# A change to a kernel

A Trainium2 kernel in raw Bass. Each change is traced through the code before it is run; then its result is given, and at the end why.

## The inputs

From the reference program:

~~~python
D_MODEL = 1024
BATCH = 1
SEQ = 128
DEPTH = 1
DEC_BATCH = 1
DEC_SEQ = 512
PAST_LEN = 256
GRID_W = 64
D_CONV = 512
CONV_K = 31
D_MLSTM = 512
N_HEADS = 4
HEAD_DIM = D_MLSTM // N_HEADS
CHUNK = 64
N_GROUPS = 4
EXPERTS_PER_GROUP = 4
N_EXPERTS = N_GROUPS * EXPERTS_PER_GROUP
TOP_K_IN_GROUP = 2
D_EXPERT = 256
N_ADA = 6
EPS = 1e-6
N_IN = 2 * D_CONV + 4 * D_MLSTM + 4 * N_HEADS + 2 * D_MODEL
kernel_name = 'hybrid_conv_mlstm_hmoe_diffusion_step'
_drawn_inputs = setup_inputs
def setup_inputs(seed: int = 0) -> dict:
    key = jax.random.key(seed)
    ks = jax.random.split(key, 32)
    nrm = lambda k, shape, s: jax.random.normal(k, shape, jnp.float32) * s
    D = D_MODEL
    f_bias = jnp.linspace(3.0, 6.0, N_HEADS, dtype=jnp.float32)
    gate_sel = jnp.array([0.0, 1.0], jnp.float32)[None, None, :, None]
    b_gates = nrm(ks[12], (DEPTH, 2, 2, N_HEADS), 0.1) + gate_sel * f_bias
    return {
        'x_prompt': nrm(ks[0], (BATCH, SEQ, D), 1.0),
        'x_sample': nrm(ks[1], (DEC_BATCH, DEC_SEQ, D), 1.0),
        'state_C': nrm(ks[2], (DEC_BATCH, DEPTH, 2, N_HEADS, HEAD_DIM, HEAD_DIM), 0.3),
        'state_n': nrm(ks[3], (DEC_BATCH, DEPTH, 2, N_HEADS, HEAD_DIM), 0.3),
        'state_m': nrm(ks[4], (DEC_BATCH, DEPTH, 2, N_HEADS), 0.5),
        'c': nrm(ks[5], (DEC_BATCH, D), 1.0),
        'c_ctx': nrm(ks[6], (D,), 1.0),
        'norm1_g': 1.0 + nrm(ks[7], (DEPTH, D), 0.05),
        'w_ada': nrm(ks[8], (DEPTH, D, N_ADA * D), 0.5 * D ** -0.5),
        'b_ada': nrm(ks[9], (DEPTH, N_ADA * D), 0.02),
        'w_in': nrm(ks[10], (DEPTH, D, N_IN), D ** -0.5),
        'b_in': nrm(ks[11], (DEPTH, N_IN), 0.02),
        'b_gates': b_gates,
        'w_dw': nrm(ks[13], (DEPTH, CONV_K, D_CONV), CONV_K ** -0.5),
        'b_dw': nrm(ks[14], (DEPTH, D_CONV), 0.02),
        'conv_ln_g': 1.0 + nrm(ks[15], (DEPTH, D_CONV), 0.05),
        'conv_ln_b': nrm(ks[16], (DEPTH, D_CONV), 0.02),
        'w_conv_out': nrm(ks[17], (DEPTH, D_CONV, D), D_CONV ** -0.5),
        'mlstm_hn_g': 1.0 + nrm(ks[18], (DEPTH, D_MLSTM), 0.05),
        'w_mlstm_out': nrm(ks[19], (DEPTH, D_MLSTM, D), D_MLSTM ** -0.5),
        'w_o': nrm(ks[20], (DEPTH, D, D), D ** -0.5),
        'norm2_g': 1.0 + nrm(ks[21], (DEPTH, D), 0.05),
        'w_rg': nrm(ks[22], (DEPTH, D, N_GROUPS), D ** -0.5),
        'b_rg': nrm(ks[23], (DEPTH, N_GROUPS), 0.01),
        'w_re': nrm(ks[24], (DEPTH, D, N_EXPERTS), D ** -0.5),
        'b_re': nrm(ks[25], (DEPTH, N_EXPERTS), 0.01),
        'w_e_gate': nrm(ks[26], (DEPTH, N_EXPERTS, D, D_EXPERT), D ** -0.5),
        'w_e_up': nrm(ks[27], (DEPTH, N_EXPERTS, D, D_EXPERT), D ** -0.5),
        'w_e_down': nrm(ks[28], (DEPTH, N_EXPERTS, D_EXPERT, D), D_EXPERT ** -0.5),
        'norm_final_g': 1.0 + nrm(ks[29], (D,), 0.05),
    }
def setup_inputs(seed=0):
    import zlib
    import numpy as np
    out = dict(_drawn_inputs(seed))
    spreads = {}
    factors = {'state_C': 8.0,
     'state_n': 8.0,
     'state_m': 8.0,
     'b_dw': 8.0,
     'conv_ln_g': 6.649,
     'conv_ln_b': 7.014,
     'mlstm_hn_g': 8.0,
     'norm2_g': 2.88,
     'b_rg': 8.0,
     'b_re': 7.197}
    for name, (base, spread) in spreads.items():
        noise = np.random.default_rng([zlib.crc32(name.encode()), seed]).standard_normal(out[name].shape)
        drawn = base * np.exp(spread * noise) if base else spread * noise
        out[name] = __import__('jax').numpy.asarray(drawn.astype(out[name].dtype))
    for name, factor in factors.items():
        out[name] = (out[name] * factor).astype(out[name].dtype)
    return out
~~~

## The kernel

This version passes the check below. Parts that the changes do not touch are left out, as marked.

~~~python
from contextlib import ExitStack
import concourse.bass as bass
from concourse import mybir
P = 128
D = 1024
KT = D // P
TP, TL = 128, 512
T = TP + TL
NT = T // P
HALF = T // 2
H, HD = 4, 128
DI = H * HD
# ... lines 13 to 22 left out
NE, GE, NG = 16, 4, 4
DE = 256
CAP = P
# ... lines 26 to 29 left out
NB = NE + OVER
NS = NB + NB % 2
# ... lines 32 to 44 left out
CH = 2048
RING = 4
NGRP, GRP = 4, 32
# ... lines 48 to 51 left out
QS = HD ** -0.5
# ... lines 53 to 57 left out
AX = mybir.AxisListType.X
MUL, ADD, SUB, MAX, MIN = ALU.mult, ALU.add, ALU.subtract, ALU.max, ALU.min
# ... lines 60 to 87 left out
UNITS = units()
# ... lines 89 to 115 left out
LOW_PARTS = 4
# ... lines 117 to 126 left out
def build(nc, a, out):
# ... lines 128 to 140 left out
    onesb = keep("onesb", [P, P], BF16)
# ... lines 142 to 152 left out
    rms = keep("rms", [P, 32])
# ... lines 154 to 220 left out
    x2 = place("x2", 0, [P, NT, D])
# ... lines 222 to 228 left out
    bsh = place("bsh", 68 * K, [P, 2, D])
    bsc = place("bsc", CV0, [P, 2, D])
# ... lines 231 to 233 left out
    rb = place("rb", R0 + 1536, [P, 20])
    iota = place("iota", R0 + 2 * K, [P, P])
    upper = place("upper", R0 + 2560, [P, P], BF16)
# ... lines 237 to 241 left out
    h2t = place("h2t", 130 * K, [P, 2, KT, P])
    RT, RU, RV = 123 * K, 117 * K + 256, R0 + 3 * K + 352
    wrs = place("wrs", RT, [P, 2, KT, GRP])
    chosen = place("chosen", RT + 2048, [P, 2, NT, NE])
    tq = place("tq", RT + 2688, [P, 2, NT, NE + 1])
    ovm = place("ovm", RT + 3392, [P, 2, NT, NE])
    picks = place("picks", RT + 4032, [P, NT, NE], BF16)
    picksum = place("picksum", RT + 4192, [P, NE], BF16)
    lead = place("lead", RU, [P, 3 * 5, GE, GE])
    rank = place("rank", RU + 960, [P, 3, 5, GE])
    tq2 = place("tq2", RU + 1216, [P, 2, 3, NE])
    lgc = place("lgc", RU + 1600, [P, 2, 20])
# ... lines 254 to 257 left out
    slotn = place("slotn", RV + 256, [P, 2, NT])
# ... lines 259 to 262 left out
    ovs = place("ovs", RV + 736, [P, NE + 2])
    extra = place("extra", RV + 832, [P, NE])
# ... lines 265 to 269 left out
    oav = place("oav", 60 * K, [P, 2, NT, P], F32R)
    r1 = place("r1", 92 * K, [P, 20, NT * NE])
    oa = place("oa", 65 * K, [P, 2, NT, P], BF16)
    obh = place("obh", 101600, [P, 2, NT, NS], F32R)
# ... lines 274 to 276 left out
    wslot = place("wslot", CV0 + 7 * K + 128, [P, NS])
    orow = place("orow", 98 * K + 512, [P, NS - NE, NE])
    h2 = place("h2", 20 * K, [P, NT, D])
# ... lines 280 to 313 left out
    psum = top.enter_context(nc.psum_tensor("psum", [P, 8, 512], F32))
# ... lines 315 to 330 left out
    act_step = sem("act_step")
# ... lines 332 to 343 left out
    gsum_done = sem("gsum_done")
# ... lines 345 to 365 left out
    lgt_pe, lgt_done = sem("lgt_pe"), sem("lgt_done")
    x2_in, x2_done = sem("x2_in"), sem("x2_done")
    wo_done, wo_free = sem("wo_done"), sem("wo_free")
    h2_ss, h2_inv, h2_rstd, h2_dve, h2_pe, h2_ev, lg_done = (
        sem(n) for n in ("h2_ss", "h2_inv", "h2_rstd", "h2_dve", "h2_pe", "h2_ev", "lg_done"))
    h2_st = sem("h2_st")
    rt_x, rt_exp, rt_pe = sem("rt_x"), sem("rt_exp"), sem("rt_pe")
    x2_left, X2_LEFT = gate_abs, 1
    cols_in, COLS_IN = gate_in, 16 * 8 + 32
    wrs_done, WRS_DONE = zeroed, 3
# ... lines 376 to 384 stand in the diff
    xg_in = [sem(f"xg_in{i}") for i in range(2)]
    xt_done, x_hi, x_lo = sem("xt_done"), sem("x_hi"), sem("x_lo")
    gu_done, sil_done, act_done, at_done, a_hi, a_lo = (
# ... lines 388 to 399 left out
    def wsrc(kind, i):
        if kind == "mod":
            block, half = divmod(i, 2)
# ... lines 403 to 453 left out
            mm = pe.matmul(dst, lh, rl, start=False, stop=(k == len(terms) - 1))
        return mm
    def load_mod(eng, j, dst, landed):
# ... lines 457 to 466 stand in the diff
        act.wait_ge(h2_pe, 2 * t + q + 1)
        act.activation(h2t[:, t % 2, 4 * q:4 * q + 4, :],
                       psum[:, 5 + q, :].rearrange("p (k n) -> p k n", k=4), ACT.Copy).then_inc(h2_ev, 1)
    def logits_out(act, t):
        act.wait_ge(lgt_pe, t + 1)
        act.activation(lgt[:, t, :], psum[:, 4, 0:P], ACT.Copy).then_inc(lgt_done, 1)
    def scaled_logits(dve, then, t0, t1):
        for t in range(t0, t1):
            dve.wait_ge(h2_rstd, t + 1)
            ins = dve.scalar_tensor_tensor(out=lg[:, t, :], in0=psum[:, 7, LG_AT[t]:LG_AT[t] + 20],
                                           scalar=rms[:, 24 + t:25 + t], in1=lgc[:, min(t, 1), :], op0=MUL, op1=ADD)
        then(ins)
    def choose(dve, then, t0, t1):
        n = t1 - t0
        sets = lg[:, t0:t1, :].rearrange("p t (s e) -> p (t s) e", e=GE)
        ahead = lead[:, 0:5 * n, :, :]
        wide = [P, 5 * n, GE, GE]
        then(dve.tensor_tensor(ahead, sets.unsqueeze(2).to_broadcast(wide), sets.unsqueeze(3).to_broadcast(wide), SUB))
        flat_sets = lead[:, 0:5 * n, :, :].rearrange("p a i j -> p a (i j)")
        then(dve.tensor_tensor(flat_sets, flat_sets,
                               tau[:, :, :].rearrange("p i j -> p (i j)").unsqueeze(1).to_broadcast([P, 5 * n, GE * GE]),
                               ALU.is_gt))
        then(dve.tensor_reduce(rank[:, 0:n, :, :].rearrange("p t s e -> p (t s) e"), ahead, AX, ADD))
        then(dve.tensor_scalar(ghot[:, 0:n, :], rank[:, 0:n, 0, :], 0.0, None, ALU.is_equal))
        for i in range(2):
            ins = dve.scalar_tensor_tensor(out=chosen[:, i, t0:t1, :].rearrange("p t (g e) -> p t g e", g=NG),
                                           in0=rank[:, 0:n, 1:5, :], scalar=float(i),
                                           in1=ghot[:, 0:n, :].unsqueeze(3).to_broadcast([P, n, NG, GE]),
                                           op0=ALU.is_equal, op1=MUL)
        then(ins)
    def experts_chosen(dve, then, t0, t1):
        n = t1 - t0
        for i in range(2):
            ins = dve.tensor_tensor(tq2[:, i, 0:n, :], chosen[:, i, t0:t1, :],
                                    iota[:, 0:NE].unsqueeze(1).to_broadcast([P, n, NE]), MUL)
        then(ins)
        then(dve.tensor_reduce(expert_of[:, :, t0:t1], tq2[:, :, 0:n, :], AX, ADD))
    def positions(dve, then, t0, t1, at, beside=((), (), (), ())):
        n = t1 - t0
        counted = psum[:, 7, at:at + n * NE].rearrange("p (t e) -> p t e", t=n)
        for i in range(2):
            dve.tensor_tensor(tq[:, i, t0:t1, 0:NE], chosen[:, i, t0:t1, :], counted, MUL)
        for one in beside[0]:
            one()
        for i in range(2):
            ins = dve.scalar_tensor_tensor(out=ovm[:, i, t0:t1, :], in0=counted, scalar=float(CAP),
                                           in1=chosen[:, i, t0:t1, :], op0=ALU.is_ge, op1=MUL)
        then(ins)
        mine = lambda t: t[:, :, t0:t1]
        for one in beside[1]:
            one()
        then(dve.tensor_reduce(mine(possel), tq[:, :, t0:t1, 0:NE], AX, ADD))
        for one in beside[2]:
            one()
        then(dve.tensor_scalar(mine(blocks), mine(possel), 1.0 / CAP, -(CAP - 1.0) / (2 * CAP), MUL, ADD))
        for one in beside[3]:
            one()
        then(dve.tensor_scalar(mine(blocks), mine(blocks), ROUND, -ROUND, ADD, ADD))
        dve.tensor_tensor(tq[:, :, t0:t1, NE], mine(blocks), mine(expert_of), ADD)
        then(dve.scalar_tensor_tensor(out=mine(place_in), in0=mine(blocks), scalar=-float(CAP), in1=mine(possel),
                                      op0=MUL, op1=ADD))
    def places_of(dve, t):
        for i in range(2):
            ins = dve.tensor_scalar(oav[:, i, t, :], iota[:, :], place_in[:, i, t:t + 1], tokval[:, t:t + 1],
# ... lines 531 to 537 stand in the diff
        def over_sum():
            dve.tensor_reduce(ovs[:, 1:NE + 1], ovx[:, :, :], AX, ADD)
        def over_scan():
            dve.tensor_tensor_scan(extra[:, :], ovs[:, 0:NE], drift[:, :], 0.0, ADD, ADD)
        def over_picked():
# ... lines 543 to 557 stand in the diff
    def group_terms(dve, then):
        gl = lg[:, :, 0:NG]
        top = r1[:, 2, 0:NT]
        then(dve.tensor_reduce(top, gl, AX, MAX))
        dve.tensor_tensor(rexp[0], gl, top.unsqueeze(2).to_broadcast([P, NT, NG]), SUB).then_inc(rt_x, 1)
    def expert_terms(dve, then):
        apart = r1[:, 3, 0:NT * NE].rearrange("p (t e) -> p t e", t=NT)
        then(dve.tensor_tensor(apart, chosen[:, 1, :, :], chosen[:, 0, :, :], SUB))
        then(dve.tensor_tensor(apart, apart, lg[:, :, NG:20], MUL))
        dve.tensor_reduce(r1[:, 1, 0:NT], apart, AX, ADD).then_inc(rt_x, 1)
    def slot_weights(dve, then):
        col = lambda n: r1[:, n, 0:NT]
        dve.wait_ge(rt_exp, 2)
        then(dve.tensor_reduce(col(7), rexp[0], AX, ADD))
        then(dve.reciprocal(col(7), col(7)))
        then(dve.tensor_scalar(col(8), r1[:, 1, 0:NT], 1.0, None, ADD))
        then(dve.reciprocal(col(8), col(8)))
        then(dve.tensor_tensor(wgt[:, 0, :], col(7), col(8), MUL))
        then(dve.tensor_tensor(wgt[:, 1, :], wgt[:, 0, :], r1[:, 1, 0:NT], MUL))
        both = wgt[:, :, :].rearrange("p i t -> p (i t)")
        then(dve.tensor_copy(w3[:, 0, :], both))
        then(dve.tensor_tensor(wfrac[:, :], both, w3[:, 0, :], SUB))
        then(dve.tensor_copy(w3[:, 1, :], wfrac[:, :]))
        then(dve.tensor_tensor(w3[:, 2, :], wfrac[:, :], w3[:, 1, :], SUB))
        dve.tensor_tensor(oa[:, :, :, :].rearrange("p i t n -> p (i t) n"), iota[:, :].unsqueeze(1).to_broadcast([P, 2 * NT, P]),
                          place_in[:, :, :].rearrange("p i t -> p (i t)").unsqueeze(2).to_broadcast([P, 2 * NT, P]), ALU.is_equal)
        hot = obh[:, :, :, :].rearrange("p i t n -> p (i t) n").bitcast(F32)
# ... lines 585 to 596 stand in the diff
        then(dve.tensor_tensor(orow[:, :, :], iota[:, 0:NS - NE].unsqueeze(2).to_broadcast([P, NS - NE, NE]),
                               incl.unsqueeze(1).to_broadcast([P, NS - NE, NE]), ALU.is_ge))
        then(dve.tensor_reduce(over_e, orow[:, :, :], AX, ADD))
        then(dve.tensor_scalar(over_e, over_e, float(NE - 1), None, MIN))
        dve.tensor_copy(expert_i[:, 0:NE], iota[:, 0:NE])
        dve.tensor_copy(expert_i[:, NE:NS], over_e)
        odds, pairs = r1[:, 18, 0:(OVER - 1) // 2], r1[:, 18, 8:9]
        then(dve.tensor_scalar(odds, iota[:, 1:OVER - 1:2], incl[:, NE - 1:NE], None, ALU.is_lt))
        then(dve.tensor_reduce(pairs, odds, AX, ADD))
        first_late, beyond = r1[:, 18, 9:10], pair_of(7)
        then(dve.tensor_scalar(first_late, pairs, 2.0 * CAP, float((NE + 1 - LATE) * CAP), MUL, ADD))
        then(dve.tensor_scalar(beyond, pair_of(6), first_late, None, ALU.is_ge))
        then(dve.scalar_tensor_tensor(out=beyond, in0=beyond, scalar=float(ZERO_ROW), in1=pair_of(6), op0=MUL, op1=MAX))
        dve.tensor_copy(row_i[:, :, :].rearrange("p t i -> p i t"), beyond)
        dve.tensor_copy(pairs_i[:, :], pairs).then_inc(tables, 1)
# ... lines 612 to 614 left out
    def buffer(b, s):
        return (0, 2, 1)[b % 3] if isinstance(b, int) and b < THREE_UNTIL else s
    def loads(b, s, u):
        return b // 3 + 1 if isinstance(b, int) and b < THREE_UNTIL else u + 1 - FEWER
# ... lines 619 to 623 left out
        return third_l[:, :, :] if n == 2 else w_l[:, 2 * n:2 * n + 2, :]
    def pair_slots(p):
        return (2 * p + 1, 1, p), (2 * p + 2, 0, p + 1)
# ... lines 627 to 642 stand in the diff
        pool.wait_ge(h2_st, 16 * NT)
        pool.wait_ge(slots, 1)
        def carry(n, ap):
# ... lines 646 to 694 left out
    def _(sp):
        def gate_inputs():
            sp.wait_ge(consts, 14)
            sp.dma_start(y_d[ZERO_ROW:ZERO_ROW + 1, :].rearrange("o (a b) -> o a b", b=P // 2),
                         mask[0:1, 0, :].bitcast(F32).unsqueeze(1).to_broadcast([1, 2 * D // P, P // 2])).then_inc(h2_st, 16)
# ... lines 700 to 706 left out
        def late_rows():
# ... lines 708 to 723 left out
            sp.dma_start(rb[:, 0:NG], a["b_rg"][0:1, :].to_broadcast([P, NG])).then_inc(late_in, 16)
            sp.dma_start(rb[:, NG:20], a["b_re"][0:1, :].to_broadcast([P, NE])).then_inc(late_in, 16)
# ... lines 726 to 751 left out
        def gate_up(b, s, pick):
            n = buffer(b, s)
            for c, name in enumerate(("w_e_gate", "w_e_up")):
# ... lines 755 to 759 left out
                else:
                    sp.wait_ge(gu_done, b - 2 if isinstance(b, int) and b <= THREE_UNTIL + 1 else b - 1)
# ... lines 762 to 854 left out
    def _(pe):
        def turn(dst, src, n=P):
            return pe.transpose(dst, src, ident[0:n, 0:n])
# ... lines 858 to 861 left out
        def keep_clock(bank, n):
            for _ in range(n):
                pe.matmul(psum[:, bank, :], identb[:, :], onesb[:, :].unsqueeze(1).to_broadcast([P, 4, P]),
                          start=True, stop=True)
# ... lines 866 to 1112 left out
        for half in range(2):
            g = UNIT_AT["wc", half]
            low_ready(g + 1)
            for m in range(4):
                for br in range(2):
# ... lines 1118 to 1124 left out
                    for k in range(4):
                        if half == 0 and m == 0:
                            pe.wait_ge(b_lo, 4 * br + k + 1)
                        cols = slice(k * 512 + m * P, k * 512 + (m + 1) * P)
                        hi, lo = w_h[:, slot, cols], w_l[:, slot, cols]
# ... lines 1130 to 1134 left out
        def turn_x2(t, q):
            if q:
                pe.wait_ge(x2_done, t + 1)
            else:
                pe.wait_ge(x2_left, X2_LEFT + t + 1)
# ... lines 1140 to 1147 stand in the diff
            if t:
                pe.wait_ge(lgt_done, t)
            for k in ks:
                rows = slice(GRP * (k % NGRP), GRP * (k % NGRP + 1))
                mm = pe.matmul(psum[rows, 4, 0:P], wrs[:, min(t, 1), k, :], h2t[:, t % 2, k, :], start=(k < NGRP),
                               stop=(k >= len(ks) - NGRP))
            mm.then_inc(lgt_pe, 1)
        def shift_terms():
            pe.wait_ge(wrs_done, WRS_DONE)
            for k in range(KT):
                rows = slice(GRP * (k % NGRP), GRP * (k % NGRP + 1))
                mm = pe.matmul(psum[rows, 7, SHIFT:SHIFT + 2], wr[:, k, :], shc[:, :, k], start=(k < NGRP),
                               stop=(k >= KT - NGRP))
            mm.then_inc(shift_pe, 1)
        def shift_rows():
            pe.wait_ge(shift_ev, SHIFT_EV)
            for v in range(2):
                mm = pe.matmul(psum[:, 7, SHIFT + 4 + 20 * v:SHIFT + 24 + 20 * v], shp[:, v:v + 1].to_broadcast([P, P]),
                               pick[:, 0:20], start=True, stop=True)
            mm.then_inc(shift_pe, 1)
        def token_logits(t, stop=True):
            pe.wait_ge(lgt_done, t + 1)
# ... lines 1170 to 1188 stand in the diff
            first = UNIT_AT["wo", 2 * half] % RING
            for t in range(NT):
                n = NT * half + t
# ... lines 1192 to 1195 left out
                for k in range(KT):
                    if n == 0:
                        pe.wait_ge(m_lo, k + 1)
                    l_hi, l_lo = mh[:, k, t * P:(t + 1) * P], ml[:, k, t * P:(t + 1) * P]
                    w_hi, w_lo = (w[:, first:first + 2, k * 256:(k + 1) * 256] for w in (w_h, w_l))
# ... lines 1201 to 1221 stand in the diff
        logits(4, range(4))
        def gate2_products(n):
            pe.wait_ge(gate2_unit_in[n], 32)
            pe.wait_ge(wo_free, 9 + n // 2)
# ... lines 1226 to 1231 stand in the diff
            mm = pe.matmul(psum[0:GRP, n // 2, (n % 2) * 256:(n % 2 + 1) * 256], ident[0:2, 0:GRP],
                           g2bias[:, n * 256:(n + 1) * 256], start=False, stop=True)
# ... lines 1234 to 1243 stand in the diff
        gate2_products(1)
# ... lines 1245 to 1253 stand in the diff
            pe.wait_ge(xg_in[s], 16 * u + 16)
            for q in range(2):
                if not (isinstance(b, int) and b == 0):
                    pe.wait_ge(x_lo, 2 * b + q - 1)
                for k in range(4):
                    mm = turn(psum[:, 2 + q, k * P:(k + 1) * P], xg[:, s, 4 * q + k:D:KT])
# ... lines 1260 to 1267 left out
        def down(s, b, first=False, last=False):
            wh, wl = down_h[:, s, :], down_l[buffer(b, s)][:, :]
            cols = lambda w, j, q: w[:, j * D + q * 512:j * D + (q + 1) * 512]
# ... lines 1271 to 1283 left out
        def row_weights():
# ... lines 1285 to 1288 left out
            mm.then_inc(rt_pe, 1)
# ... lines 1290 to 1334 left out
        def add_rows(t, late, q, start=False, stop=False):
            cols = slice(q * 512, (q + 1) * 512)
# ... lines 1337 to 1375 left out
    def _(act):
        def raw_hi(g):
# ... lines 1378 to 1380 left out
            act.activation(w_h[:, g % RING, :], w_raw[:, g % RING, :], ACT.Copy).then_inc(hi_done, 1)
# ... lines 1382 to 1495 left out
        def evacuate(tile, kind, i):
# ... lines 1497 to 1557 left out
            elif kind == "q":
                act.wait_ge(u_done, CT)
                act.activation(halves(qt[:, i, :]), pair(tile), ACT.Identity, bias=bqs[:, i:i + 1],
                               scale=QS).then_inc(z_free, 1)
# ... lines 1562 to 1565 left out
            elif kind == "o":
# ... lines 1567 to 1569 left out
                for h in ((), (0, 1), (2, 3), ())[i]:
                    act.wait_ge(hn_pe, h + 1)
                    act.activation(hmt[:, h, :], head_psum(h), ACT.Copy,
                                   scale=vcol[:, V_HN + h:V_HN + h + 1]).then_inc(hmt_done, 1)
                if i == 3:
                    act.activation(sga[:, :, :], sga[:, :, :], ACT.Sigmoid).then_inc(sga_done, 1)
            elif kind == "gmb":
# ... lines 1577 to 1584 left out
                if i == 3:
                    act.wait_ge(ln_inv, 1)
                    act.activation(lnr[:, :], lnr[:, :], ACT.Sqrt).then_inc(ln_rstd, 1)
                    for c in range(CT):
                        act.wait_ge(ln_norm, c + 1)
                        act.activation(conv[:, accp(c), 0:YW], conv[:, accp(c), 0:YW], ACT.Silu,
                                       bias=vcol[:, V_LB + c:V_LB + c + 1], scale=vcol[:, V_LG + c:V_LG + c + 1]).then_inc(ln_y, 1)
        def mod_out(block):
# ... lines 1593 to 1595 left out
            act.activation(modrow8[:, :], psum[:, block % 2, :], ACT.Copy).then_inc(z_free, 1)
        def mod_cols(block):
            act.wait_ge(tiny_done, block + 1)
            act.activation(mods[:, block, :], psum[:, block % 2, 0:8], ACT.Copy).then_inc(mods_in, 1)
        def first_half(part):
            cols = slice(part * (CH // 2), (part + 1) * (CH // 2))
            raw_landed(act, NRAW_ADA)
            chunk_used(act, 0)
            act.activation(w_h[:, NRAW_ADA % RING, cols], w_raw[:, NRAW_ADA % RING, cols],
                           ACT.Copy).then_inc(hi_done if part else hi_part, 1)
        def input_high(k):
            act.wait_ge(h_mod, k + 1)
            act.activation(hh[:, k, :], xt[:, k, :], ACT.Copy).then_inc(h_hi, 1)
# ... lines 1609 to 1633 left out
        for g, (kind, i) in enumerate(UNITS):
# ... lines 1635 to 1648 left out
            if kind == "wc":
                for m in range(4 * i, 4 * i + 4):
                    act.wait_ge(m_sum, m + 1)
                    act.activation(mh[:, m, :], mrg[:, m % 2, 0, :], ACT.Copy).then_inc(m_hi, 1)
                if i == 1:
                    act.wait_ge(ab_done, 16)
                    for t in range(NT):
                        src = a["x_prompt"][0] if t == 0 else a["x_sample"][0, (t - 1) * P:t * P, :]
                        act.dma_start(x2[:, t, :], src).then_inc(x2_in, 16)
        def w_hi(s, b, u, c):
            n = buffer(b, s)
            landed = 16 * loads(b, s, u)
            if c == 2:
                act.wait_ge(down_in[n], landed + 16 * (n == 2))
                act.activation(down_h[:, s, :], down_raw[n][:, :], ACT.Copy).then_inc(d_hi, 1)
            else:
# ... lines 1665 to 1668 left out
                act.activation(w_h[:, 2 * s + c, :], raw_of(b, s, c), ACT.Copy).then_inc(e_hi, 1)
        def squares(t, cols, at):
            act.activation(hsqr[:, cols], x2[:, t, cols], ACT.Square, accum_out=rms[:, at:at + 1]).then_inc(h2_ss, 1)
# ... lines 1672 to 1686 stand in the diff
            for q in range(2):
                x2_out(act, t, q)
            if t == 3:
                x2_out(act, NT - 1, 0)
            if t == 0:
# ... lines 1692 to 1705 stand in the diff
        gate2_rows(0)
        for c in range(2):
            w_hi(0, 0, 0, c)
# ... lines 1709 to 1713 left out
        act.activation(rms[:, 31:32], ones[:, 0:1], ACT.Silu)
        def gate2_out(v):
            act.wait_ge(z_done, len(TILES) + 5 + v)
            for q in range(2):
                ins = act.activation(bg2[:, v, q * 512:(q + 1) * 512], psum[:, GATE_ROWS[v][q], :], ACT.Copy)
            ins.then_inc(z_free, 1)
        def x_high(s, b, q, first=False):
# ... lines 1721 to 1723 left out
            act.activation(xh[:, s, 4 * q:4 * q + 4, :], psum[:, 2 + q, :].rearrange("p (k n) -> p k n", k=4),
                           ACT.Copy).then_inc(x_hi, 1)
        def a_high(b, first=False):
# ... lines 1727 to 1729 left out
            act.activation(ah[:, :, :], psum[:, 4, 0:DE].rearrange("p (j n) -> p j n", j=2), ACT.Copy).then_inc(a_hi, 1)
        def y_left(s, j, b, first=False):
# ... lines 1732 to 1734 left out
            act.activation(yy[:, s, 0:512], psum[:, 5, :], ACT.Copy).then_inc(y_act, 1)
        def late_high(late, b):
            act.wait_ge(e_used, b + 1)
            for q in range(2):
                act.activation(y_hi[late][:, q * 512:(q + 1) * 512], psum[:, 5 + q, :], ACT.Copy).then_inc(y_act, 1)
# ... lines 1740 to 1748 left out
        def slot(b, s, u, last=False):
            early = b if isinstance(b, int) else 2
# ... lines 1751 to 1782 left out
        for t in range(NT):
            act.wait_ge(f_sum, t + 1)
            act.activation(fsq[:, :], yo[:, t, :], ACT.Square, accum_out=rms[:, t:t + 1]).then_inc(f_ss, 1)
            act.wait_ge(f_inv, t + 1)
            act.activation(rms[:, 8 + t:9 + t], rms[:, 8 + t:9 + t], ACT.Sqrt).then_inc(f_rstd, 1)
# ... lines 1788 to 1792 left out
    def _(dve):
        steps = [0]
        def then(ins):
            steps[0] += 1
            ins.then_inc(dve_step, 1)
            dve.wait_ge(dve_step, steps[0])
        dve.memset(cs[:, :, :], 0.0).then_inc(zeroed, 1)
        dve.wait_ge(consts, 2)
        dve.tensor_reduce(pick[:, :], ident[:, :].rearrange("p (j v) -> p v j", j=NGRP), AX, ADD).then_inc(pick_done, 1)
# ... lines 1802 to 1807 left out
        dve.reciprocal(rms[:, 8:8 + NT], rms[:, 8:8 + NT]).then_inc(x_inv, 1)
        dve.wait_ge(x_rstd, 1)
        for t in range(NT):
            dve.tensor_scalar(x5[:, t, :], x5[:, t, :], rms[:, 8 + t:9 + t], None, MUL).then_inc(x_scaled, 1)
# ... lines 1812 to 1821 left out
        def modulate(k):
            for v, cols in ((0, slice(0, TP)), (1, slice(TP, T))):
                ins = dve.tensor_scalar(xt[:, k, cols], xt[:, k, cols], sc1[:, k, v:v + 1], sh1[:, k, v:v + 1], MUL, ADD)
            ins.then_inc(h_mod, 1)
# ... lines 1826 to 1863 left out
        def conv_taps(*taps_of):
            for n in range(max(last - first for _, first, last in taps_of)):
                for c, first, last in taps_of:
# ... lines 1867 to 1873 left out
                    if k == 0:
                        if c:
                            dve.wait_ge(conv_step, left_psum[c - 1])
                        ins = dve.tensor_scalar(after, src, w, vcol[:, V_BDW + c:V_BDW + c + 1], MUL, ADD)
                    else:
                        dve.wait_ge(conv_step, last_tap[c])
                        ins = dve.scalar_tensor_tensor(out=after, in0=src, scalar=w, in1=before, op0=MUL, op1=ADD)
# ... lines 1881 to 1904 left out
        then(dve.scalar_tensor_tensor(out=gz[0:64, 1, :], in0=gz[0:64, 1, :], scalar=0.0, in1=gz[0:64, 2, :], op0=MIN,
                                      op1=SUB))
# ... lines 1907 to 1944 left out
        def weigh(n):
# ... lines 1946 to 1953 left out
            if i < NT - 1:
                ins = dve.tensor_scalar(kw[:, n % 2, :], ktok[:, h, c, :], wt[:, n % 2, last:last + 1], None, MUL)
            ins.then_inc(p_done, 1)
        def low_part(j, part):
            g = LOW_BY_DVE[j]
            cols = slice(part * (CH // LOW_PARTS), (part + 1) * (CH // LOW_PARTS))
# ... lines 1960 to 1968 left out
        for n in range(NSTEP):
# ... lines 1970 to 1999 left out
            if i == NT - 1:
# ... lines 2001 to 2008 left out
                else:
                    for t in range(NT):
                        ins = dve.scalar_tensor_tensor(out=ktok[:, h, t, :], in0=num[:, t, 0:HD], scalar=dn[:, 2, t:t + 1],
# ... lines 2012 to 2020 left out
        dve.tensor_tensor(heads, heads, hrs[:, 1, :].unsqueeze(2).to_broadcast([P, H * NT, HD]), MUL).then_inc(hn_scaled, 1)
# ... lines 2022 to 2114 left out
        def add_mixed(n):
            half, t = n // NT, n % NT
            v, cols = min(t, 1), slice(half * 512, (half + 1) * 512)
            dve.wait_ge(wo_done, n + 1)
            dve.tensor_tensor(tmp[:, n % 2, :], psum[:, wo_bank(n), :], bg1[:, v, cols], MUL).then_inc(wo_free, 1)
            dve.wait_ge(wo_free, n + 1)
            ins = dve.tensor_tensor(x2[:, t, cols], x2[:, t, cols], tmp[:, n % 2, :], ADD)
            ins.then_inc(x2_done if half else x2_left, 1)
# ... lines 2123 to 2130 left out
        for v in range(2):
            ins = dve.tensor_tensor(wrs[:, v, :, :], wr[:, :, :], scol[:, v, :].unsqueeze(2).to_broadcast([P, KT, GRP]), MUL)
        ins.then_inc(wrs_done, 1)
        def x2_inverse(t):
            dve.wait_ge(h2_ss, SQUARED[t])
            first_part = float(D * EPS) if t < NT - 1 else rms[:, 22:23]
            second_part = None if t < NT - 1 else float(D * EPS)
# ... lines 2138 to 2178 stand in the diff
            dve.wait_ge(x_hi, 2 * b + q + 1)
            dve.tensor_tensor(xl[:, s, 4 * q:4 * q + 4, :], psum[:, 2 + q, :].rearrange("p (k n) -> p k n", k=4),
                              xh[:, s, 4 * q:4 * q + 4, :].bitcast(F32), SUB).then_inc(x_lo, 1)
# ... lines 2182 to 2184 left out
                              SUB).then_inc(a_lo, 1)
        def y_right(s, j, b, first=False):
            dve.wait_ge(e_used, b + 1)
# ... lines 2188 to 2199 stand in the diff
            then(ins)
            for j in range(LATE):
                ins = dve.scalar_tensor_tensor(out=tokrel[:, j, :], in0=iota[:, 0:NT], scalar=-float(P),
                                               in1=tokf[:, j:j + 1].to_broadcast([P, NT]), op0=MUL, op1=ADD)
            then(ins)
            for j in range(LATE):
                ins = dve.tensor_tensor(onehot[j][:, :, :], iota[:, :].unsqueeze(1).to_broadcast([P, NT, P]),
                                        tokrel[:, j, :].unsqueeze(2).to_broadcast([P, NT, P]), ALU.is_equal)
            ins.then_inc(hots, 1)
        def late_low_rows(late, b, base):
            for q in range(2):
                cols = slice(q * 512, (q + 1) * 512)
# ... lines 2212 to 2214 left out
        def slot(b, s, u, last=False):
            early = b if isinstance(b, int) else 2
# ... lines 2217 to 2225 left out
            if early > 0:
                dve.wait_ge(at_done, b)
            weight = wslot[:, b:b + 1] if isinstance(b, int) else wslot[:, bass.ds(b, 1)]
            dve.scalar_tensor_tensor(out=act_[:, :], in0=psum[:, s, DE:2 * DE], scalar=weight, in1=sil[:, :],
# ... lines 2230 to 2235 stand in the diff
                y_right(1 - s, u - 1 + s, b - 1, early == 1)
        for b in range(LOOP_AT):
            slot(b, b % 2, b // 2)
        pairs = pair_count(dve)
        with dve.Fori(LOOP_AT // 2, pairs - 1) as p:
            for one in pair_slots(p):
                slot(*one)
# ... lines 2243 to 2262 left out
        for t in range(NT + 1):
# ... lines 2264 to 2268 left out
            if t:
                dve.wait_ge(f_ss, t)
                then(dve.tensor_scalar(rms[:, 7 + t:8 + t], rms[:, t - 1:t], 1.0 / D, EPS, MUL, ADD))
                dve.reciprocal(rms[:, 7 + t:8 + t], rms[:, 7 + t:8 + t]).then_inc(f_inv, 1)
            if t < NT:
                dve.wait_ge(f_gated, t + 1)
                dve.tensor_tensor(yo[:, t, :], yo[:, t, :], x2[:, t, :], ADD).then_inc(f_sum, 1)
# ... lines 2276 to 2298 left out
~~~

## The check

Each version is built for the chip and then run in the instruction-level simulator with its race detector on. The run must end, and the outputs must be finite and agree with the reference within bounds. A version can fail by a data race, a semaphore race, a deadlock, NaN or inf, wrong values, a read of memory that it has not written, or a refusal by the build. The simulator fills memory that was never written with NaN and refuses most reads of bytes that still belong to an earlier tile. The race detector takes semaphore waits and drains, with what follows from them, as order. Queue order serves between TensorE's matmuls and transposes, except in the row-tile case below; on another engine it does not order a compute instruction's write after an earlier compute instruction's read, whatever the distance. It also counts as data races, when nothing orders them, two engines on one PSUM bank and 32-partition quadrant, reads included; two matmuls from different row tiles of one tiling mode into one bank and quadrant; and two Pool instructions in which different Q7 cores both read or both write the same 16 partitions, the cores being counted from each operand's start partition. A wait on an engine's compute instruction covers its earlier compute instructions. Most reads of SBUF or PSUM bytes last written under another tensor's name are refused, padding included.

## Change 1, to the kernel above

~~~diff
--- before.py
+++ after.py
@@ -376,9 +376,8 @@
     lgc_done, LGC_DONE = zeroed, 4
     shift_pe, SHIFT_PE = tiny_done, NRAW_ADA // 2
     shift_ev, SHIFT_EV = cs_done, 2
-    h2_evd, H2_EVD = gsum_done, 2
     h2_half, H2_HALF = consts, 17
-    h2_scaled, H2_SCALED = act_step, 1
+    h2_evd, H2_EVD = gsum_done, 1
     picked, hots, slots, tables = sem("picked"), sem("hots"), sem("slots"), sem("tables")
     e_hi, e_lo, d_hi, d_lo, e_used = (sem(n) for n in ("e_hi", "e_lo", "d_hi", "d_lo", "e_used"))
     slot_set = sem("slot_set")
@@ -457,10 +456,11 @@
         for v in range(2):
             eng.dma_start(dst[:, v, :], mod2_d[v:v + 1, j * D:(j + 1) * D].to_broadcast([P, D])).then_inc(landed, 16)
     LG_AT = (0, 20, 40, 64, 84)
-    COUNTS, LATE_COUNTS = 160, 208
+    ROUTED = 2
+    COUNTS, LATE_COUNTS = 160, 160 + ROUTED * NE
     SHIFT = 112
     GATE_ROWS = ((5, 7), (1, 4))
-    SQUARED = (1, 2, 3, 5, 6)
+    SQUARED = (1, 3, 4, 5, 6)
     def x2_out(act, t, q):
         if t >= 2:
             act.wait_ge(lgt_pe, t - 1)
@@ -531,7 +531,7 @@
                                     ALU.is_equal, MUL)
         return ins
     def last_positions(dve, then):
-        totals = psum[:, 7, LATE_COUNTS + 2 * NE:LATE_COUNTS + 3 * NE]
+        totals = psum[:, 7, LATE_COUNTS + (NT - ROUTED) * NE:LATE_COUNTS + (NT - ROUTED + 1) * NE]
         def over():
             dve.tensor_tensor(ovx[:, :, :], totals.unsqueeze(2).to_broadcast([P, NE, 4]),
                               limits[:, :].unsqueeze(1).to_broadcast([P, NE, 4]), ALU.is_gt)
@@ -543,15 +543,14 @@
             both = lambda t: t.rearrange("p i t e -> p (i t) e")
             dve.tensor_tensor(both(tq[:, :, :, 0:NE]), both(ovm[:, :, :, :]),
                               extra[:, :].unsqueeze(1).to_broadcast([P, 2 * NT, NE]), MUL)
-        positions(dve, then, 3, NT, LATE_COUNTS, ((over,), (over_sum,), (over_scan,), (over_picked,)))
-        dve.tensor_reduce(slotn[:, :, :], tq[:, :, :, :], AX, ADD)
-        for t in range(3, NT):
-            ins = places_of(dve, t)
-        then(ins)
+        positions(dve, then, ROUTED, NT, LATE_COUNTS, ((over,), (over_sum,), (over_scan,), (over_picked,)))
+        then(dve.tensor_reduce(slotn[:, :, :], tq[:, :, :, :], AX, ADD))
         dve.tensor_tensor(obh[:, :, :, :].rearrange("p i t n -> p (i t) n"),
                           iota[:, 0:NS].unsqueeze(1).to_broadcast([P, 2 * NT, NS]),
                           slotn[:, :, :].rearrange("p i t -> p (i t)").unsqueeze(2).to_broadcast([P, 2 * NT, NS]),
                           ALU.is_equal).then_inc(hots, 1)
+        for t in range(ROUTED, NT):
+            places_of(dve, t).then_inc(picked, 1)
     def slot_table(dve):
         dve.wait_ge(rt_pe, 3)
         dve.tensor_scalar(slot_i[:, :], psum[:, 6, 0:NS], float(EMPTY * P), None, ADD).then_inc(slots, 1)
@@ -585,12 +584,13 @@
         for k in range(3):
             ins = dve.tensor_tensor(obw[:, k, :, :], hot, w3[:, k, :].unsqueeze(2).to_broadcast([P, 2 * NT, NS]), MUL)
         ins.then_inc(hots, 1)
+    def weight_table(dve, then):
+        dve.wait_ge(rt_pe, 4)
+        then(dve.tensor_reduce(wslot[:, :], psum[:, 6, 4 * NS:7 * NS].rearrange("p (k n) -> p n k", k=3), AX, ADD))
     def late_tables(dve, then):
         pair_of = lambda n: r1[:, n, 0:2 * NT].rearrange("p (i t) -> p i t", i=2)
         incl = r1[:, 10, 0:NE]
-        dve.wait_ge(rt_pe, 4)
-        dve.tensor_tensor(incl, extra[:, :], ovs[:, 1:NE + 1], ADD)
-        then(dve.tensor_reduce(wslot[:, :], psum[:, 6, 4 * NS:7 * NS].rearrange("p (k n) -> p n k", k=3), AX, ADD))
+        then(dve.tensor_tensor(incl, extra[:, :], ovs[:, 1:NE + 1], ADD))
         dve.scalar_tensor_tensor(out=incl, in0=incl, scalar=-(NE - 1.0), in1=iota[:, 0:NE], op0=ADD, op1=ADD)
         then(dve.scalar_tensor_tensor(out=pair_of(6), in0=slotn[:, :, :], scalar=float(CAP), in1=place_in[:, :, :], op0=MUL, op1=ADD))
         over_e = r1[:, 17, 0:NS - NE]
@@ -627,16 +627,11 @@
     def experts_pool(pool):
         pool.wait_ge(mod_in, 16 * 6)
         for t in range(NT):
-            v = min(t, 1)
-            left = 0
-            if t == NT - 1:
-                left = 512
-                pool.wait_ge(x2_left, X2_LEFT + NT)
-                pool.tensor_tensor(h2[:, t, 0:left], x2[:, t, 0:left], bsc[:, v, 0:left], MUL)
+            pool.wait_ge(x2_left, X2_LEFT + t + 1)
+            pool.tensor_tensor(h2[:, t, 0:512], x2[:, t, 0:512], bsc[:, min(t, 1), 0:512], MUL).then_inc(h2_half, 1)
+        for t in range(ROUTED):
             pool.wait_ge(x2_done, t + 1)
-            pool.tensor_tensor(h2[:, t, left:D], x2[:, t, left:D], bsc[:, v, left:D], MUL).then_inc(h2_half, 1)
-            pool.wait_ge(h2_scaled, H2_SCALED + t + 1)
-            pool.tensor_tensor(h2[:, t, :], h2[:, t, :], bsh[:, v, :], ADD).then_inc(h2_dve, 1)
+            pool.tensor_tensor(h2[:, t, 512:D], x2[:, t, 512:D], bsc[:, min(t, 1), 512:D], MUL).then_inc(h2_half, 1)
         pool.wait_ge(h2_dve, NT)
         pool.dma_start(h2_d[(NT - 1) * P:NT * P, :], h2[:, NT - 1, :]).then_inc(h2_last_st, 16)
         pool.wait_ge(h2_last_st, 16)
@@ -1140,8 +1135,7 @@
             if t:
                 pe.wait_ge(h2_ev, 2 * t + q - 1)
             for k in range(4):
-                bank = 5 if t == NT - 1 and k >= 2 else 5 + q
-                mm = turn(psum[:, bank, k * P:(k + 1) * P], x2[:, t, 512 * q + k:512 * q + 512:4])
+                mm = turn(psum[:, 5 + q, k * P:(k + 1) * P], x2[:, t, 512 * q + k:512 * q + 512:4])
             mm.then_inc(h2_pe, 1)
         def logits(t, ks=range(KT)):
             pe.wait_ge(h2_ev, 2 * t + 1 + (len(ks) == KT))
@@ -1170,19 +1164,22 @@
             return pe.matmul(psum[:, 7, LG_AT[t]:LG_AT[t] + 20], lgt[:, t, :], pick[:, 0:20], start=True, stop=stop)
         def early_counts():
             pe.wait_ge(picked, 1)
-            for t in range(3):
+            for t in range(ROUTED):
                 for s in range(t):
                     pe.matmul(psum[:, 7, COUNTS + t * NE:COUNTS + (t + 1) * NE], onesb[:, :], picks[:, s, :], start=(s == 0), stop=False)
                 mm = pe.matmul(psum[:, 7, COUNTS + t * NE:COUNTS + (t + 1) * NE], upper[:, :], picks[:, t, :], start=(t == 0), stop=True)
             mm.then_inc(rt_pe, 1)
         def late_counts():
             pe.wait_ge(picked, 2)
+            late = NT - ROUTED
             cols = lambda n, m: psum[:, 7, LATE_COUNTS + n * NE:LATE_COUNTS + m * NE]
-            pe.matmul(cols(0, 3), onesb[:, :], picksum[:, :].unsqueeze(1).to_broadcast([P, 3, NE]), start=True, stop=False)
-            pe.matmul(cols(1, 3), onesb[:, :], picks[:, 3:4, :].to_broadcast([P, 2, NE]), start=False, stop=False)
-            pe.matmul(cols(2, 3), onesb[:, :], picks[:, 4, :], start=False, stop=False)
-            pe.matmul(cols(0, 1), upper[:, :], picks[:, 3, :], start=False, stop=False)
-            pe.matmul(cols(1, 2), upper[:, :], picks[:, 4, :], start=False, stop=True).then_inc(rt_pe, 1)
+            spread = lambda one, n: one.unsqueeze(1).to_broadcast([P, n, NE])
+            pe.matmul(cols(0, late + 1), onesb[:, :], spread(picksum[:, :], late + 1), start=True, stop=False)
+            for n in range(late):
+                pe.matmul(cols(n + 1, late + 1), onesb[:, :], spread(picks[:, ROUTED + n, :], late - n), start=False, stop=False)
+            for n in range(late):
+                mm = pe.matmul(cols(n, n + 1), upper[:, :], picks[:, ROUTED + n, :], start=False, stop=(n == late - 1))
+            mm.then_inc(rt_pe, 1)
         for half in range(2):
             for i in range(2):
                 low_ready(UNIT_AT["wo", 2 * half + i])
@@ -1201,21 +1198,22 @@
                     for x, (l, r) in enumerate(((l_hi, w_hi), (l_hi, w_lo), (l_lo, w_hi))):
                         mm = pe.matmul(psum[:, wo_bank(n), :], l, r, start=(k == 0 and x == 0),
                                        stop=(k == KT - 1 and x == 2))
-                    if half and t == NT - 1 and k == 1:
+                    if half and t == ROUTED + 1 and k == 1:
                         pe.wait_ge(lgc_done, LGC_DONE)
-                        for early in range(3):
+                        for early in range(ROUTED):
                             last = token_logits(early)
                         last.then_inc(lg_done, 1)
-                    if half and t and k == 3:
+                    if half and t and k == 4:
                         turn_x2(t - 1, 0)
                         turn_x2(t - 1, 1)
-                    if half and t == NT - 1 and k == 5:
+                    if half and t == NT - 1 and k == 2:
+                        early_counts()
+                    if half and t == NT - 1 and k == 6:
                         turn_x2(t, 0)
-                        early_counts()
                 mm.then_inc(wo_done, 1)
+                if half and t == 0:
+                    shift_terms()
                 if half and t == 1:
-                    shift_terms()
-                if half and t == 2:
                     shift_rows()
                 if half and t:
                     logits(t - 1)
@@ -1226,6 +1224,8 @@
             if n == 0:
                 pe.wait_ge(mod2_st, 32)
             for k in range(KT):
+                if n and k % 2:
+                    keep_clock(4, 1)
                 rows = slice(GRP * (k % NGRP), GRP * (k % NGRP + 1))
                 mm = pe.matmul(psum[rows, n // 2, (n % 2) * 256:(n % 2 + 1) * 256], cs[:, k, :],
                                w_more[:, n, k * 256:(k + 1) * 256], start=(k < NGRP), stop=(KT - NGRP < k))
@@ -1234,10 +1234,9 @@
             mm.then_inc(z_done, 1)
         gate2_products(0)
         turn_x2(4, 1)
-        token_logits(3)
-        token_logits(4, stop=False)
+        for t in range(ROUTED, NT):
+            token_logits(t, stop=(t < NT - 1))
         pe.wait_ge(h2_ev, 2 * NT)
-        pe.wait_ge(h2_evd, H2_EVD)
         for k in range(4, KT):
             mm = pe.matmul(psum[:, 7, LG_AT[4]:LG_AT[4] + 20], h2t[:, 0, k, :], wrs[:, 1, k, 0:20], start=False, stop=(k == KT - 1))
         mm.then_inc(lg_done, 1)
@@ -1245,9 +1244,12 @@
         late_counts()
         gate2_products(2)
         pe.wait_ge(hots, 1)
-        for n in range(2 * NT):
-            mm = pe.matmul(psum[:, 6, 0:NS], oav[:, n // NT, n % NT, :], obh[:, n // NT, n % NT, :],
-                           start=(n == 0), stop=(n == 2 * NT - 1))
+        for t in range(NT):
+            if t >= ROUTED:
+                pe.wait_ge(picked, 2 + t - ROUTED + 1)
+            for i in range(2):
+                mm = pe.matmul(psum[:, 6, 0:NS], oav[:, i, t, :], obh[:, i, t, :], start=(t == 0 and i == 0),
+                               stop=(t == NT - 1 and i == 1))
         mm.then_inc(rt_pe, 1)
         gate2_products(3)
         def turn_x(s, u, b):
@@ -1672,15 +1674,11 @@
         def x2_rstd(t):
             act.wait_ge(h2_inv, t + 1)
             act.activation(rms[:, 24 + t:25 + t], rms[:, 24 + t:25 + t], ACT.Sqrt, scale=float(D)).then_inc(h2_rstd, 1)
-        def h2_scale(t):
-            act.wait_ge(h2_half, H2_HALF + t + 1)
-            act.wait_ge(h2_rstd, t + 1)
-            act.activation(h2[:, t, :], h2[:, t, :], ACT.Copy, scale=rms[:, 24 + t:25 + t]).then_inc(h2_scaled, 1)
         for t in range(NT - 1):
-            if t == 3:
+            if t == 1:
                 act.wait_ge(x2_left, X2_LEFT + NT)
                 squares(NT - 1, slice(0, 512), 22)
-                act.wait_ge(h2_ss, NT - 1)
+                act.wait_ge(h2_ss, 2)
             act.wait_ge(x2_done, t + 1)
             squares(t, slice(0, D), 16 + t)
             x2_rstd(t)
@@ -1692,14 +1690,11 @@
                 act.wait_ge(shift_pe, SHIFT_PE + 1)
                 act.activation(shp[:, :], psum[:, 7, SHIFT:SHIFT + 2], ACT.Copy).then_inc(shift_ev, 1)
             logits_out(act, t)
-            h2_scale(t)
         logits_out(act, NT - 1)
         act.wait_ge(x2_done, NT)
         squares(NT - 1, slice(512, D), 20)
-        act.wait_ge(h2_pe, 2 * NT)
-        act.activation(h2t[:, 0, 4:6, :], psum[:, 6, 0:256].rearrange("p (k n) -> p k n", k=2), ACT.Copy).then_inc(h2_ev, 1)
+        x2_out(act, NT - 1, 1)
         x2_rstd(NT - 1)
-        h2_scale(NT - 1)
         def gate2_rows(n):
             act.wait_ge(z_done, len(TILES) + 2 * n + 2)
             act.activation(g2row[:, n * 512:(n + 1) * 512], psum[:, n, :], ACT.Copy).then_inc(z_free, 1)
@@ -2138,41 +2133,61 @@
             then(dve.tensor_scalar(rms[:, 24 + t:25 + t], rms[:, 16 + t:17 + t], first_part, second_part, ADD,
                                    *(() if t < NT - 1 else (ADD,))))
             dve.reciprocal(rms[:, 24 + t:25 + t], rms[:, 24 + t:25 + t]).then_inc(h2_inv, 1)
-        for t in range(NT - 1):
-            add_mixed(NT + t)
-            x2_inverse(t)
-            if t == 2:
-                dve.wait_ge(shift_pe, SHIFT_PE + 2)
-                dve.tensor_tensor(lgc[:, :, :], psum[:, 7, SHIFT + 4:SHIFT + 44].rearrange("p (v n) -> p v n", v=2),
-                                  rb[:, :].unsqueeze(1).to_broadcast([P, 2, 20]), ADD).then_inc(lgc_done, 1)
+        def h2_right(t):
+            dve.wait_ge(x2_done, t + 1)
+            dve.tensor_tensor(h2[:, t, 512:D], x2[:, t, 512:D], bsc[:, min(t, 1), 512:D], MUL).then_inc(h2_evd, 1)
+        def h2_rows(t):
+            if t < ROUTED:
+                dve.wait_ge(h2_half, H2_HALF + NT + t + 1)
+            else:
+                dve.wait_ge(h2_half, H2_HALF + NT)
+                dve.wait_ge(h2_evd, H2_EVD + t - ROUTED + 1)
+            dve.wait_ge(h2_rstd, t + 1)
+            dve.scalar_tensor_tensor(out=h2[:, t, :], in0=h2[:, t, :], scalar=rms[:, 24 + t:25 + t], in1=bsh[:, min(t, 1), :],
+                                     op0=MUL, op1=ADD).then_inc(h2_dve, 1)
+        add_mixed(NT)
+        x2_inverse(0)
+        add_mixed(NT + 1)
+        h2_rows(0)
+        x2_inverse(1)
+        dve.wait_ge(shift_pe, SHIFT_PE + 2)
+        dve.tensor_tensor(lgc[:, :, :], psum[:, 7, SHIFT + 4:SHIFT + 44].rearrange("p (v n) -> p v n", v=2),
+                          rb[:, :].unsqueeze(1).to_broadcast([P, 2, 20]), ADD).then_inc(lgc_done, 1)
+        h2_rows(1)
+        add_mixed(NT + 2)
+        h2_right(2)
         dve.wait_ge(lg_done, 1)
-        scaled_logits(dve, then, 0, 3)
-        choose(dve, then, 0, 3)
-        dve.tensor_tensor(picks[:, 0:3, :], chosen[:, 0, 0:3, :], chosen[:, 1, 0:3, :], ADD).then_inc(picked, 1)
-        experts_chosen(dve, then, 0, 3)
-        then(dve.tensor_tensor(tq2[:, 0, 0, :], picks[:, 0, :], picks[:, 1, :], ADD))
-        dve.tensor_tensor(picksum[:, :], tq2[:, 0, 0, :], picks[:, 2, :], ADD)
+        scaled_logits(dve, then, 0, ROUTED)
+        choose(dve, then, 0, ROUTED)
+        dve.tensor_tensor(picks[:, 0:ROUTED, :], chosen[:, 0, 0:ROUTED, :], chosen[:, 1, 0:ROUTED, :], ADD).then_inc(picked, 1)
+        x2_inverse(2)
+        experts_chosen(dve, then, 0, ROUTED)
+        dve.tensor_tensor(picksum[:, :], picks[:, 0, :], picks[:, 1, :], ADD)
+        h2_rows(2)
+        add_mixed(NT + 3)
+        h2_right(3)
         dve.wait_ge(rt_pe, 1)
-        positions(dve, then, 0, 3, COUNTS)
+        positions(dve, then, 0, ROUTED, COUNTS)
+        x2_inverse(3)
+        h2_rows(3)
         add_mixed(2 * NT - 1)
-        dve.wait_ge(x2_done, NT)
-        for t in range(3):
+        h2_right(NT - 1)
+        x2_inverse(NT - 1)
+        for t in range(ROUTED):
             places_of(dve, t)
-        dve.wait_ge(h2_pe, 2 * NT)
-        dve.tensor_copy(h2t[:, 0, 6:8, :], psum[:, 5, 256:512].rearrange("p (k n) -> p k n", k=2)).then_inc(h2_evd, 1)
-        x2_inverse(NT - 1)
         def w_lo(s, b, c):
             dve.wait_ge(e_hi, 2 * b + c + 1)
             dve.tensor_tensor(low_of(b, s)[:, c, :], raw_of(b, s, c), w_h[:, 2 * s + c, :].bitcast(F32),
                               SUB).then_inc(e_lo, 1)
         dve.wait_ge(lg_done, 2)
-        scaled_logits(dve, then, 3, NT)
-        choose(dve, then, 3, NT)
-        dve.tensor_tensor(picks[:, 3:NT, :], chosen[:, 0, 3:NT, :], chosen[:, 1, 3:NT, :], ADD).then_inc(picked, 1)
-        experts_chosen(dve, then, 3, NT)
-        group_terms(dve, then)
+        scaled_logits(dve, then, ROUTED, NT)
+        choose(dve, then, ROUTED, NT)
+        dve.tensor_tensor(picks[:, ROUTED:NT, :], chosen[:, 0, ROUTED:NT, :], chosen[:, 1, ROUTED:NT, :], ADD).then_inc(picked, 1)
+        h2_rows(NT - 1)
+        experts_chosen(dve, then, ROUTED, NT)
         dve.wait_ge(rt_pe, 2)
         last_positions(dve, then)
+        group_terms(dve, then)
         expert_terms(dve, then)
         slot_table(dve)
         def x_low(s, b, q):
@@ -2188,12 +2203,12 @@
             if not first:
                 dve.wait_ge(y_st[s], 16 * (j + FILL))
             dve.tensor_copy(yy[:, s, 512:D], psum[:, 6, :]).then_inc(y_dve, 1)
+        slot_weights(dve, then)
         w_lo(0, 0, 0)
-        slot_weights(dve, then)
         x_low(0, 0, 0)
         x_low(0, 0, 1)
         w_lo(0, 0, 1)
-        late_tables(dve, then)
+        weight_table(dve, then)
         def one_hots(last):
             for j in range(LATE):
                 ins = dve.tensor_copy(tokf[:, j:j + 1], slot_i[:, bass.ds(last - (LATE - 1) + j, 1)])
@@ -2230,6 +2245,8 @@
                                      op0=MUL, op1=MUL).then_inc(act_done, 1)
             if not last:
                 w_lo(1 - s, b + 1, 1)
+            if isinstance(b, int) and b == 0:
+                late_tables(dve, then)
             if last:
                 late_low_rows(0, b - 1, b)
             elif early > 0:
~~~

### Trace

1. Hunks in order.
 - Semaphores: `h2_evd` base becomes 1 on `gsum_done`; `h2_scaled` goes.
 - Constants: ROUTED = 2, LATE_COUNTS = 192, `SQUARED = (1, 3, 4, 5, 6)`.
 - `last_positions`: split at tile 2; `hots` now precedes late `places_of`, each of which increments `picked`.
 - `weight_table` is split from `late_tables`.
 - Pool: left halves of all five tiles, right halves of tiles 0 and 1.
 - PE: plain `turn_x2` banks, new counts, moved shift and early products, `keep_clock(4, 1)`, per-tile waits before the slot product.
 - ACT: squares of tile 4's left half move to t=1; `h2_scale` goes; `x2_out(act, NT - 1, 1)` does the last evacuation.
 - DVE: `h2_right`, `h2_rows`, reordered routing; `late_tables` moves into slot 0.

2. Bank 7 columns. Logits end at 104. SHIFT covers 112 to 156. Early counts take 160 to 192. Late counts take 4*16 from 192 to 256. `totals` is 192+48 to 256. Nothing overlaps and the bank has 512.

3. Do the late counts add up? The first product puts picksum in blocks 0..3. The loop adds picks[2] to 1..3, picks[3] to 2..3 and picks[4] to 3. `upper` then adds the own tile to 0, 1, 2. Block 3 holds the total over five tiles. Only the first has start=True, so no bits are cleared in the middle. Early counts: t=0 is `upper` alone; t=1 is ones times picks[0], then `upper` on picks[1]. Its start clears bits of a finished group only. `picksum` holds at most 2, exact in bf16.

4. Who else is on bank 7? `token_logits(0..1)` waits `lgc_done` 4, after the DVE's shift read. `early_counts` waits `picked` 1, issued after the scaled logits. Question: may `token_logits(2)` collide with `positions(..., COUNTS)`? It follows `turn_x2(4, 1)`, which waits `x2_done` 5. That increment is in `add_mixed(2 * NT - 1)`, after positions, whose last read is behind a `then`. Closed. `late_counts` waits `picked` 2, after the second scaled logits. No PE write to bank 7 in the printed lines precedes the `hots` wait, and `hots` comes after the reads of `totals`.

5. Squares. ACT increments `h2_ss` for tile 0 (1), tile 4 left (2), tile 1 (3), tile 2 (4), tile 3 (5), tile 4 right (6). This matches SQUARED. hsqr is reused after `h2_ss` 2, or after an `x2_rstd` that waits on the DVE, which waited on the square.

6. h2 bytes. Pool increments: five left halves reach 17+5, rights reach 23 and 24. `h2_rows(0)` waits 17+5+0+1 = 23 and row 1 waits 24. Rows 2..4 wait 22 and `h2_evd` 1+1, 1+2, 1+3, given by `h2_right` in the order 2, 3, 4. The previous value H2_EVD=2 was the level after one increment, so base 1 agrees. `h2_rstd` is waited before the scale is read. `h2_dve` rises in tile order and ends at NT, which the pool awaits before its store. The arithmetic is right: (x2*bsc)*rstd + bsh.

7. Deadlock walk over half 1.
 - n=5: PE ends with `shift_terms`, waiting `wrs_done`. The DVE adds tile 0, then needs `h2_ss` 1 from ACT, which needs `x2_done` 1.
 - n=6: k=4 turns tile 0. `shift_rows` waits the ACT copy, which needs only `shift_terms` and the tile 0 turns. The DVE's `add_mixed(NT + 1)` precedes `h2_rows(0)`, which needs the pool and `h2_rstd` 1; both are free.
 - n=7: turns of tile 1 need `x2_done` 2, already issued. `x2_inverse(1)` needs `h2_ss` 3; ACT reaches it after `logits_out(0)`, fed at n=6.
 - n=8: k=1 needs lgc and `lgt_done` 2; logits(1) ended n=7. The DVE waits `lg_done` 1 after `add_mixed(7)`, so `x2_done` 3 for the k=4 turns is out.
 - n=9: k=2 `early_counts` needs `picked` 1, issued before `add_mixed(8)`. k=4 needs `x2_done` 4; k=6 needs `h2_ev` 7, from `x2_out(3,0)` behind `h2_inv` 4. The DVE gives that in `x2_inverse(3)`, before it waits `wo_done` 10. No cycle.
 - Tail: `x2_inverse(4)` needs `h2_ss` 6, behind `logits_out(4)`, which PE feeds with `logits(4, range(4))` after `h2_ev` 9. No cycle.

8. Last evacuation. `x2_out(4,1)` waits `h2_pe` 10, then brings `h2_ev` to 10. PE waits `h2_ev` 2*NT before reading h2t[:,0,4:8] and before writing bank 6 with slots. For tile 4 `x2_out` waits `lgt_pe` 3, so logits(2) is through with that h2t half. Dropping the DVE copy leaves no orphan wait.

9. `keep_clock(4, 1)` writes all 512 columns of bank 4 in products 1, 2 and 3. Is ACT still reading bank 4? The last read is `logits_out(4)`, and `token_logits(4)` waits `lgt_done` 5 before product 1. The open group is in bank 0 or 1, so start=True clears no bit of it. The bf16 operands are the same helper's. Bank 4's later gate rows and transposes are TensorE writes in queue order. Where identb is written is left out.

10. Slot product. `picked` reaches 2 with the late picks, then 3, 4, 5 for tiles 2, 3, 4. PE waits t+1. Tiles 0 and 1 of oav were written before `hots`. obh is covered by `hots` 1. The slotn reduction is now behind `then`, and tq column NE was written before positions' last `then`. `place_in` also is behind it.

11. DVE hazards without queue order. `picksum` reads picks, whose write is before waited steps in `experts_chosen`. tmp[n%2] is rewritten after the `wo_free` wait of n+1, which covers the add of n. `h2_rows` waits on `h2_right` by semaphore. lead and tq2 are reused after many waited steps.

12. Earlier lifetime of h2. The pool now writes 20K to 40K after the first left add rather than after `x2_done` 1. That add follows `wo_done` 1, and PE had waited for all eight `m_lo`, so the merge is over. mh and ml were still read at the old start of these writes, so they lie elsewhere. DVE lines 2123 to 2130 are left out.

13. Longer lifetimes. bsc is read until `h2_right(4)`; wslot at CV0+7K+128 overlaps its end, but `weight_table` runs later on the same engine, behind waited steps. bsh (68K to 76K) misses oav (60K to 65K) and oa (65K to 67.5K). Loads that reuse these bytes are in left-out SP lines.

14. `late_tables` in slot 0. r1 (92K to 98.25K), orow, ovs, extra and slotn must outlive the first activation and the low parts of block 1. `tables` increments before the DVE asks for `pair_count`, so the printed order has no cycle. Loads gated on `tables`, and third_l's place, are left out.

15. `slot_weights` now precedes `w_lo(0, 0, 0)`. It waits `rt_exp` 2, and both `rt_x` increments are issued before `slot_table`. `weight_table` still waits `rt_pe` 4 where the old code did, and its wslot is written before the slot 0 product reads it.

16. Weighing. Every printed count and order holds. The riskiest new access in print is `token_logits(2)` on bank 7 against the DVE's positions, closed by `pe.wait_ge(x2_done, t + 1)` in `turn_x2`. What remains is the later `late_tables` and the shifted lifetimes of h2, bsc and bsh against unseen placements; a fault there could be a data race, a refused read or a hang. The forecast is a pass.

Verdict before the run: it passes the check (chance of passing: 70 in 100).

### Result

The version passed the check. It also gave the right result on a Trainium2 chip.

## Why change 1 passed

A near version failed with a data race:

~~~text
PsumBankConflict: PSUM bank conflict (core 0): Activation READ(psum) and the earlier PE WRITE(psum) both use PSUM bank 4, partitions 0-31, and nothing orders them: the earlier instruction is PE instruction #3144 and engine Activation is only synchronized with PE instructions through #3133.
Prior Instruction I-4564 :  PE Matmult out=[dt.float32@psum_set+2048:[[4096, 128], [1, 512]]] in=[dt.bfloat16@onesb_set:[[128, 128], [0, 4], [1, 128]], dt.bfloat16@identb_set:[[128, 128], [1, 128]]] start_tensor_calc=True stop_tensor_calc=True tile_size=(128, 128) tile_position=(0, 0) 
[cut]
~~~

From that version to this one:

~~~diff
--- before.py
+++ after.py
@@ -1225,5 +1225,5 @@
                 pe.wait_ge(mod2_st, 32)
             for k in range(KT):
-                if k % 2:
+                if n and k % 2:
                     keep_clock(4, 1)
                 rows = slice(GRP * (k % NGRP), GRP * (k % NGRP + 1))
~~~

The easiest break was the added `keep_clock(4, 1)`, a TensorE write over all of bank 4. ACT reads that bank in `logits_out(act, NT - 1)`, which waits only `lgt_pe` 5, given by `logits(4, range(4))`.

`gate2_products(0)` follows those logits with no `lgt_done` 5 wait between them in the printed lines. With `if k % 2:` its clock matmuls could meet ACT's read. The near run reported this: an Activation READ and PE instruction #3144, whose operands are `onesb_set` and `identb_set`, both on bank 4, with ACT synchronized only through #3133. The message does not name the ACT instruction; `logits_out` of tile 4 is likely.

`if n and k % 2:` drops the clock matmuls from product 0. Products 1 to 3 come after `token_logits(4)`, whose `pe.wait_ge(lgt_done, t + 1)` waits for 5, so the read is finished. The open accumulation groups are in bank `n // 2`, 0 or 1, so `start=True` in bank 4 clears none of their bits.

The deciding rule is the checker's, seen in the message: two engines on one bank and quadrant need an order. The PSUM page states the same collision for the chip; the near version's chip behaviour is not run.

The trace in hindsight. The forecast was right. Step 9 decided it, though step 16 ranked `token_logits(2)` as riskier.

False words:
- Step 4, "No PE write to bank 7 in the printed lines precedes the `hots` wait": `token_logits`, both counts and the shift products do; none stands between `late_counts` and that wait.
- Step 7, ACT copy "needs only `shift_terms` and the tile 0 turns": `x2_rstd(0)` comes first and needs `h2_inv` 1, given before `add_mixed(NT + 1)`, so no cycle.
- Step 9, "The last read is `logits_out(4)`": `gate2_out` and `a_high` read bank 4 later.

Steps 9, 12, 13 and 14 rested partly on left-out lines (`identb`, placements, loads). The pass settles those doubts for the simulator; the chip run gave the right result too.

To carry over. When filler matmuls are added to keep TensorE busy, check for each call that every other engine's read of the target bank has been waited for before that call. Matmuls of the first product may precede a wait that protects the later ones.
